# A change to a kernel

A Trainium2 kernel in Tile. Each change is traced through the code before it is run; then its result is given, and at the end why.

## The inputs

From the reference program:

~~~python
D_MODEL = 1024
BATCH = 1
SEQ = 256
DEPTH = 2
D_FF = 2816
CHUNK = 128
A_GROUPS = 8
A_GROUP_DIM = 128
A_WIDTH = A_GROUPS * A_GROUP_DIM
B_HEAD_DIM = 64
B_WIDTH = D_MODEL
B_HEADS = B_WIDTH // B_HEAD_DIM
DECAY_LORA = 64
AAA_LORA = 64
MV_LORA = 32
GATE_WIDTH = 2 * D_MODEL
SHIFT_WIDTH_FIRST = 3 * B_WIDTH + DECAY_LORA + AAA_LORA
SHIFT_WIDTH_REST = SHIFT_WIDTH_FIRST + MV_LORA
IN_WIDTH_FIRST = GATE_WIDTH + 2 * A_WIDTH + SHIFT_WIDTH_FIRST
IN_WIDTH_REST = GATE_WIDTH + 2 * A_WIDTH + SHIFT_WIDTH_REST
NORM_EPS = 1e-6
LN_EPS = 1e-5
GN_EPS = 64e-5
kernel_name = "hybrid_gmlp_rwkv7_macaron"
_first_inputs = setup_inputs
_narrow_inputs = setup_inputs
~~~

The reference program's inputs, by name, type and shape:

~~~text
x: float32 [1, 256, 1024]
w_in_first: float32 [1024, 7296]
mu_first: float32 [3200]
w_in_rest: float32 [1, 1024, 7328]
mu_rest: float32 [1, 3232]
rwkv_v0: float32 [1, 1024]
rwkv_v2: float32 [1, 32, 1024]
ffn1_norm: float32 [2, 1024]
ffn1_w_gu: float32 [2, 1024, 5632]
ffn1_w_down: float32 [2, 2816, 1024]
mix_norm: float32 [2, 1024]
sgu_ln_g: float32 [2, 1024]
sgu_ln_b: float32 [2, 1024]
sgu_w_s: float32 [2, 8, 128, 128]
sgu_b_s: float32 [2, 8, 128]
rwkv_w0: float32 [2, 1024]
rwkv_w2: float32 [2, 64, 1024]
rwkv_a0: float32 [2, 1024]
rwkv_a2: float32 [2, 64, 1024]
rwkv_k_k: float32 [2, 1024]
rwkv_k_a: float32 [2, 1024]
rwkv_r_k: float32 [2, 16, 64]
rwkv_gn_g: float32 [2, 1024]
rwkv_gn_b: float32 [2, 1024]
w_proj_a: float32 [2, 1024, 1024]
w_proj_b: float32 [2, 1024, 1024]
w_out: float32 [2, 1024, 1024]
ffn2_norm: float32 [2, 1024]
ffn2_w_gu: float32 [2, 1024, 5632]
ffn2_w_down: float32 [2, 2816, 1024]
final_norm: float32 [1024]
~~~

## The kernel

This version passes the check below. Parts that the changes do not touch are left out, as marked.

~~~python
import math
from contextlib import ExitStack
import concourse.bass as bass
import concourse.tile as tile
from concourse import mybir
from concourse.masks import make_identity
from concourse._compat import with_exitstack
F32 = mybir.dt.float32
F32R = mybir.dt.float32r
AF = mybir.ActivationFunctionType
ALU = mybir.AluOpType
AX = mybir.AxisListType
PSUM = bass.MemoryType.PSUM
P = 128
D = 1024
NK = D // P
NTB = 2
KAPPA = math.exp(-0.5)
NORM_EPS = 1e-6
LN_EPS = 1e-5
GN_EPS = 64e-5
RAW_BUFS = 3
HL_BUFS = 4
Z_BUFS = 10
W_BUFS = 19
LD_BUFS = 2
T_BUFS = 8
V_MU, V_MUT, V_MUV, V_A0, V_KK, V_KA, V_RK, V_GG, V_GB, V_BS, V_V0, V_N = (
    0, 24, 25, 26, 34, 42, 50, 58, 66, 74, 82, 90)
class Trunk:
    def __init__(self, ctx, tc, a, out):
# ... lines 32 to 34 left out
        pool = lambda name, bufs, **k: ctx.enter_context(tc.tile_pool(name=name, bufs=bufs, **k))
# ... lines 36 to 44 left out
    def nm(self, s):
        self.uid += 1
        return f"{s}_{self.uid}"
    def zt(self, shape, dt=F32):
        return self.zp.tile(shape, dt, tag="z", name=self.nm("z"))
    def wt(self, shape, dt=F32):
        return self.zp.tile(shape, dt, tag="w", name=self.nm("w"), bufs=W_BUFS)
    def ld(self, shape):
        return self.zp.tile(shape, F32, tag="ld", name=self.nm("ld"), bufs=LD_BUFS)
    def tt(self, shape, dt=F32):
        return self.tp.tile(shape, dt, tag="t", name=self.nm("t"))
    def st(self, shape, tag, bufs=None):
        return self.sp.tile(shape, F32, tag=tag, name=self.nm(tag), bufs=bufs)
    def gp(self):
        return self.gps.tile([P, 512], F32, tag="g", name=self.nm("g"))
    def mp(self):
        return self.mps.tile([P, 512], F32, tag="m", name=self.nm("m"))
    def ht(self, alloc=None):
        alloc = alloc or self.zt
        return [[alloc([P, 4, NTB * P], F32R) for _ in range(2)] for _ in range(2)]
    def first_consts(self):
        nc, cp = self.nc, self.cp
        self.ident = cp.tile([P, P], F32, name="ident")
        make_identity(nc, self.ident)
        self.mhalf = cp.tile([P, 1], F32, name="mhalf")
        nc.gpsimd.memset(self.mhalf, -0.5)
    def consts(self):
        nc, cp = self.nc, self.cp
        self.blk1 = cp.tile([P, P], F32, name="blk1")
# ... lines 74 to 79 left out
        self.tri2 = cp.tile([P, P], F32, name="tri2")
        nc.gpsimd.affine_select(out=self.tri2, in_=self.blk1, compare_op=ALU.is_ge, fill=0.0, base=0,
                                pattern=[[1, P]], channel_multiplier=-1)
        self.mask = cp.tile([P, P], F32, name="mask")
# ... lines 84 to 89 left out
        self.cent = cp.tile([P, P], F32, name="cent")
        nc.vector.scalar_tensor_tensor(self.cent, self.blk1, -1.0 / 64, self.ident, ALU.mult, ALU.add)
        self.vec, self.omm, self.omka, self.hka = [], [], [], []
    def layer_vectors(self, l):
        nc, a = self.nc, self.a
        rows = self.zt([P, P])
# ... lines 96 to 108 left out
        ps = self.mp()
        nc.tensor.transpose(ps[:, :P], rows, self.ident)
        vec = self.cp.tile([P, V_N], F32, name=f"vec{l}")
        nc.vector.tensor_copy(vec, ps[:, :V_N])
        omm = self.cp.tile([P, 26], F32, name=f"omm{l}")
        nc.vector.tensor_scalar(omm, vec[:, 0:26], -1.0, 1.0, ALU.mult, ALU.add)
        omka = self.cp.tile([P, 8], F32, name=f"omka{l}")
        nc.vector.tensor_scalar(omka, vec[:, V_KA:V_KA + 8], -0.5, 1.0, ALU.mult, ALU.add)
        hka = self.cp.tile([P, 8], F32, name=f"hka{l}")
# ... lines 118 to 124 left out
    def col_units(self, w, c0, n=512, nk=2):
        v = w[:, c0:c0 + n].rearrange("(k p) c -> p k c", p=P)
        return [(v[:, k:k + nk, :], nk, n) for k in range(0, w.shape[0] // P, nk)]
    def plan(self):
# ... lines 129 to 139 left out
        for l in range(self.depth):
            w_in = a["w_in_first"] if l == 0 else a["w_in_rest"][l - 1]
            def ffn(n):
                for c in self.gu_order:
                    u.extend(self.col_units(a[f"{n}_w_gu"][l], 512 * c))
                u.extend(self.col_units(a[f"{n}_w_down"][l], 0, 1024, 1))
            ffn("ffn1")
            G, U, V, R = 0, 2048, 3072, 4096
# ... lines 148 to 170 left out
    def pump(self):
        nc = self.nc
        with self.tc.high_priority(offset=2000):
            while self.n_load < min(len(self.units), self.n_used + RAW_BUFS + HL_BUFS - 1):
                ap, nk, n = self.units[self.n_load]
                t = self.wp.tile([P, nk, n], F32, tag="wr", name=self.nm("wr"), bufs=RAW_BUFS)
# ... lines 177 to 183 left out
    def emit_split(self):
        nc = self.nc
        ap, nk, n = self.units[self.n_split]
        raw = self.raw.pop(self.n_split)
        hi = self.wp.tile([P, nk, n], F32R, tag="wh", name=self.nm("wh"))
        lo = self.wp.tile([P, nk, n], F32R, tag="wl", name=self.nm("wl"))
        nc.scalar.copy(hi, raw)
        nc.vector.tensor_tensor(lo, raw, hi.bitcast(F32), ALU.subtract)
        self.split[self.n_split] = (hi, lo)
        self.n_split += 1
    def take(self):
        while self.n_split <= self.n_used:
            self.pump()
        r = self.split.pop(self.n_used)
        self.n_used += 1
        self.pump()
        return r
    def mm3(self, ps, xh, xl, wh, wl, first, last):
        mm = self.nc.tensor.matmul
        mm(ps, lhsT=xh, rhs=wh, start=first, stop=False)
        mm(ps, lhsT=xh, rhs=wl, start=False, stop=False)
        mm(ps, lhsT=xl, rhs=wh, start=False, stop=last)
    def chunk_a(self, x, token_first):
        xh, xl = x
        ps = [self.gp() for _ in range(NTB)]
        def go(tb, u, k0):
            hi, lo = u
            for k in range(2):
                kt = k0 + k
                ts = slice(tb * P, tb * P + P)
                self.mm3(ps[tb], xh[kt // 4][:, kt % 4, ts], xl[kt // 4][:, kt % 4, ts], hi[:, k, :], lo[:, k, :],
                         kt == 0, kt == NK - 1)
        if token_first:
            us = []
            for i in range(4):
                us.append(self.take())
                go(0, us[i], 2 * i)
            for i in range(4):
                go(1, us[i], 2 * i)
        else:
            for i in range(4):
                u = self.take()
                for tb in range(NTB):
                    go(tb, u, 2 * i)
        return ps
    def chunk_b(self, x):
        xh, xl = x
        ps = [self.gp().rearrange("p (i t) -> p i t", i=2) for _ in range(2)]
        mm = self.nc.tensor.matmul
# ... lines 233 to 245 left out
    def block_b(self, x):
        xh, xl = x
        ps = self.gp()[:, 0:256]
        hi, lo = self.take()
        mm = self.nc.tensor.matmul
        for kt in range(NK):
            mm(ps, lhsT=hi[:, kt, :], rhs=xh[kt // 4][:, kt % 4, :], start=kt == 0, stop=False)
            mm(ps, lhsT=hi[:, kt, :], rhs=xl[kt // 4][:, kt % 4, :], start=False, stop=False)
            mm(ps, lhsT=lo[:, kt, :], rhs=xh[kt // 4][:, kt % 4, :], start=False, stop=kt == NK - 1)
        return ps
    def transpose_split(self, src, xh, xl, tb):
        nc = self.nc
        n = src.shape[1] // P
        ps = self.mp()
        for i in range(n):
            nc.tensor.transpose(ps[:, i * P:(i + 1) * P], src[:, i * P:(i + 1) * P], self.ident)
        pv = ps.rearrange("p (k t) -> p k t", t=P)[:, :n, :]
        hi = xh[:, :n, tb * P:tb * P + P]
        lo = xl[:, :n, tb * P:tb * P + P]
        nc.scalar.copy(hi, pv)
        nc.vector.tensor_tensor(lo, pv, hi.bitcast(F32), ALU.subtract)
    def bcast(self, vec, alloc=None, queue=None):
        t = (alloc or self.ld)([P, D])
        (queue or self.nc.gpsimd).dma_start(t, vec.partition_broadcast(P))
        return t
    def norm_begin(self):
        self.ss = [self.st([P, 2], "ss") for _ in range(NTB)]
        self.h = [None] * NTB
    def norm_half(self, tb, j, g):
        nc = self.nc
        if j == 0:
            self.h[tb] = self.zt([P, D])
        js = slice(512 * j, 512 * j + 512)
        x = self.x[tb][:, js]
        nc.scalar.activation(self.tt([P, 512]), x, AF.Square, scale=1.0 / 32, accum_out=self.ss[tb][:, j:j + 1])
        nc.vector.tensor_tensor(self.h[tb][:, js], x, g[:, js], ALU.mult)
    def norm_scale(self, tb):
        nc, h = self.nc, self.h[tb]
        r = self.st([P, 1], "rs")
        nc.vector.tensor_scalar(r, self.ss[tb][:, 0:1], self.ss[tb][:, 1:2], NORM_EPS, ALU.add, ALU.add)
        nc.gpsimd.tensor_tensor(r, r, self.mhalf, ALU.pow)
        nc.vector.tensor_scalar(h[:, 0:512], h[:, 0:512], r, None, ALU.mult)
        nc.scalar.mul(h[:, 512:1024], h[:, 512:1024], r)
        return h
    def norm_finish(self, tb, xt):
        h = self.norm_scale(tb)
        for j in range(2):
            self.transpose_split(h[:, 512 * j:512 * j + 512], xt[0][j], xt[1][j], tb)
    def ffn(self, l, n, ht, before, after, aside=None):
        nc, dff = self.nc, self.dff
        nkd = dff // P
        gates = {}
        aT = []
        def put_act(t, k0, k1):
            aT.append((k0, k1, t))
        for ci, c in enumerate(self.gu_order):
            ps = self.chunk_a(ht, ci == 0)
            if ci == 2 and aside:
                aside()
            c0, c1 = 512 * c, 512 * c + 512
# ... lines 306 to 332 left out
        ps = [[self.gp() for _ in range(2)] for _ in range(NTB)]
        def go(tb, u, kt):
            hi, lo = u
            ts = slice(tb * P, tb * P + P)
            xh, xl = act[kt]
            for j in range(2):
                js = slice(512 * j, 512 * j + 512)
                self.mm3(ps[tb][j], xh[:, ts], xl[:, ts], hi[:, 0, js], lo[:, 0, js], kt == 0, kt == nkd - 1)
        tail = min(HL_BUFS, nkd)
# ... lines 342 to 353 left out
    def residual(self, tb, ps, scale, after):
        nc = self.nc
        if tb == 0:
            self.norm_begin()
        for j in range(2):
            s = self.x[tb][:, 512 * j:512 * j + 512]
            nc.vector.scalar_tensor_tensor(s, ps[j], scale, s, ALU.mult, ALU.add)
            self.norm_half(tb, j, self.g)
        self.save_x(tb)
        after(tb)
    def load_x(self, queues):
        self.x = [self.wt([P, D]) for _ in range(NTB)]
        for tb in range(NTB):
            queues[tb].dma_start(self.x[tb], self.xsrc[tb])
    def save_x(self, tb):
        if tb == 0:
            self.n_x += 1
        if self.n_x < 3 * self.depth:
            self.xsrc[tb] = self.xspill[self.n_x % 2][tb]
            self.nc.gpsimd.dma_start(self.xsrc[tb], self.x[tb])
    def sgu_weights(self, l):
# ... lines 375 to 380 left out
        for h in range(2):
            ps = self.mp()
            for i in range(4):
                nc.tensor.transpose(ps[:, i * P:(i + 1) * P], ws[:, 4 * h + i, :], self.ident)
            nc.scalar.copy(wsT[:, 4 * h:4 * h + 4, :].rearrange("p g t -> p (g t)"), ps)
        return wsT
    def sgu_v_half(self, st, j, ps):
        nc = self.nc
        if j == 0:
            st["v"], st["u"] = [], []
            st["s"] = [self.st([P, 2, 6], "bsv") for _ in range(NTB)]
        st["v"].append(self.zt([P, NTB, 512]))
        for tb in range(NTB):
            v = st["v"][j][:, tb, :]
            nc.scalar.activation(v, ps[tb], AF.Gelu_apprx_tanh)
            nc.vector.bn_stats(st["s"][tb][:, j, :], v)
    def sgu_v_norm(self, l, st):
# ... lines 398 to 400 left out
        for tb in range(NTB):
            mv = self.st([P, 2], "mv")
            nc.vector.bn_aggr(mv, st["s"][tb].rearrange("p a b -> p (a b)"))
            r = self.st([P, 1], "rs")
            nc.vector.tensor_scalar(r, mv[:, 1:2], LN_EPS, None, ALU.add)
            nc.gpsimd.tensor_tensor(r, r, self.mhalf, ALU.pow)
            for j in range(2):
                v = st["v"][j][:, tb, :]
                js = slice(512 * j, 512 * j + 512)
                nc.vector.tensor_scalar(v, v, mv[:, 0:1], r, ALU.subtract, ALU.mult)
                nc.vector.tensor_tensor(v, v, g[:, js], ALU.mult)
                nc.gpsimd.tensor_tensor(v, v, b[:, js], ALU.add)
    def sgu_u_half(self, st, ps):
        nc = self.nc
        u = self.zt([P, NTB, 512])
        st["u"].append(u)
        for tb in range(NTB):
            nc.scalar.activation(u[:, tb, :], ps[tb], AF.Gelu_apprx_tanh)
    def sgu_mix(self, l, st):
        nc = self.nc
        wsT = st["wsT"]
        yT = [[], []]
        bs = self.vec[l][:, V_BS:V_BS + 8]
        for j in range(2):
            for p in range(2):
                yT[p].append(self.zt([P, 4, NTB * P], F32R))
            for tb in range(NTB):
                ps = self.mp()
                for i in range(4):
                    nc.tensor.matmul(ps[:, i * P:(i + 1) * P], lhsT=wsT[:, 4 * j + i, :],
                                     rhs=st["v"][j][:, tb, i * P:(i + 1) * P], start=True, stop=True)
                for i in range(4):
                    g = 4 * j + i
                    u = st["u"][j][:, tb, i * P:(i + 1) * P]
                    nc.vector.scalar_tensor_tensor(u, ps[:, i * P:(i + 1) * P], bs[:, g:g + 1], u, ALU.add, ALU.mult)
                self.transpose_split(st["u"][j][:, tb, :], yT[0][j], yT[1][j], tb)
        return yT
    def shift(self, l, o, ps, col, rows=slice(0, P)):
        nc = self.nc
        nc.scalar.mul(o, ps, self.omm[l][rows, col:col + 1])
        nc.vector.scalar_tensor_tensor(o[:, 1:256], ps[:, 0:255], self.vec[l][rows, col:col + 1], o[:, 1:256],
                                       ALU.mult, ALU.add)
    def rwkv_tail(self, l, ht, st):
        nc = self.nc
        ps = self.block_b(ht)
# ... lines 446 to 451 left out
        if l:
            ps = self.block_b(ht)
            self.shift(l, wd[96:128, :], ps[96:128, :], V_MUV, slice(96, 128))
        st["ec"] = self.st([P, 8, 4], "ec", 1)
    def rwkv_cols(self, l, ht, j, g):
        ps = self.chunk_b(ht)
        o = (self.zt if g else self.wt)([P, 4, 256])
        for i in range(4):
            self.shift(l, o[:, i, :], ps[i // 2][:, i % 2, :], V_MU + 8 * j + 4 * g + i)
        return o
    def rwkv_rates(self, l, g, st, gr):
        nc, a = self.nc, self.a
        V = self.vec[l]
        mm = nc.tensor.matmul
        k_, v_ = gr["k"], gr["v"]
        TTm = nc.vector.tensor_tensor
        gs = slice(512 * g, 512 * g + 512)
        lw = self.ld([P, 2, 512])
        nc.gpsimd.dma_start(lw[0:64, 0, :], a["rwkv_w2"][l][:, gs])
        nc.gpsimd.dma_start(lw[64:65, 0, :], a["rwkv_w0"][l].rearrange("(o d) -> o d", o=1)[:, gs])
        nc.gpsimd.dma_start(lw[64:128, 1, :], a["rwkv_a2"][l][:, gs])
        if l:
            nc.gpsimd.dma_start(lw[96:128, 0, :], a["rwkv_v2"][l - 1][:, gs])
        pn = self.mp().rearrange("p (b h) -> p b h", h=8)[:, 0:NTB, :]
        for q in range(2):
            sq = self.tt([P, 2, 256])
            for i in range(2):
                c = V_KK + 4 * g + 2 * q + i
                nc.scalar.activation(sq[:, i, :], k_[:, 2 * q + i, :], AF.Square, scale=V[:, c:c + 1])
                for tb in range(NTB):
                    h = 4 * q + 2 * i
                    mm(pn[:, tb, h:h + 2], lhsT=sq[:, i, tb * P:tb * P + P], rhs=self.blk1[:, 0:P:64],
                       start=True, stop=True)
        rn = self.st([P, NTB, 8], "rn", 2)
        nc.vector.tensor_scalar(rn, pn, 1e-24, None, ALU.max)
        nc.gpsimd.tensor_tensor(rn, rn, self.mhalf.rearrange("p (a b) -> p a b", b=1).broadcast_to([P, NTB, 8]),
                                ALU.pow)
        gr["rn"] = rn
        sg = self.wt([P, NTB, 512])
        for tb in range(NTB):
            ps = self.mp()
            mm(ps, lhsT=st["wd"][0:65, tb * P:tb * P + P], rhs=lw[0:65, 0, :], start=True, stop=True)
            nc.scalar.activation(sg[:, tb, :], ps, AF.Tanh, scale=0.5)
            nc.vector.tensor_scalar(sg[:, tb, :], sg[:, tb, :], 0.5, 0.5, ALU.mult, ALU.add)
        gr["sg"] = sg
        gr["at"] = []
        for q in range(2):
            hp0 = 4 * g + 2 * q
            ps = self.mp().rearrange("p (i t) -> p i t", i=2)
            at = self.tt([P, 2, 256])
            for i in range(2):
                hs = slice((2 * q + i) * P, (2 * q + i) * P + P)
                mm(ps[:, i, :], lhsT=lw[64:128, 1, hs], rhs=st["ad"][64:128, :], start=True, stop=True)
                nc.scalar.activation(at[:, i, :], ps[:, i, :], AF.Tanh, scale=0.5,
                                     bias=V[:, V_A0 + hp0 + i:V_A0 + hp0 + i + 1])
            gr["at"].append(at)
        for q in range(2 if l else 0):
            hp0 = 4 * g + 2 * q
            v2 = v_[:, 2 * q:2 * q + 2, :]
            ps = self.mp().rearrange("p (i t) -> p i t", i=2)
            vm = self.tt([P, 2, 256])
            for i in range(2):
                hs = slice((2 * q + i) * P, (2 * q + i) * P + P)
                mm(ps[:, i, :], lhsT=lw[96:128, 0, hs], rhs=st["wd"][96:128, :], start=True, stop=True,
                   tile_position=(96, 0))
                nc.scalar.activation(vm[:, i, :], ps[:, i, :], AF.Tanh, scale=0.5,
                                     bias=V[:, V_V0 + hp0 + i:V_V0 + hp0 + i + 1])
            d = self.tt([P, 2, 256])
            nc.gpsimd.dma_start(d, self.vspill[g][:, 2 * q:2 * q + 2, :])
            TTm(d, d, v2, ALU.subtract)
            nc.vector.scalar_tensor_tensor(d, vm, 1.0, d, ALU.add, ALU.mult)
            nc.vector.scalar_tensor_tensor(v2, d, 0.5, v2, ALU.mult, ALU.add)
        if l == 0 and self.depth > 1:
            nc.gpsimd.dma_start(self.vspill[g], v_)
    def rwkv_pairs(self, l, g, st, gr):
        nc = self.nc
        V = self.vec[l]
        mm = nc.tensor.matmul
        TTm = nc.vector.tensor_tensor
        c8 = lambda t: t.rearrange("p i (c s) -> p (i c) s", s=64)
        jb, jk = g, 1 - g
        for q in range(2):
            hp0 = 4 * g + 2 * q
            k2, r2 = (gr[n][:, 2 * q:2 * q + 2, :] for n in ("k", "r"))
            at, rn = gr["at"][q], gr["rn"]
            ps = self.mp().rearrange("p (i t) -> p i t", i=2)
            for i in range(2):
                hs = slice((2 * q + i) * P, (2 * q + i) * P + P)
                for tb in range(NTB):
                    mm(ps[:, i, tb * P:tb * P + P], lhsT=gr["sg"][:, tb, hs], rhs=self.tri2, start=True, stop=True)
            E, Ei = self.tt([P, 2, 256]), self.tt([P, 2, 256])
            nc.scalar.activation(E, ps, AF.Exp, scale=-KAPPA)
            nc.scalar.activation(Ei, ps, AF.Exp, scale=KAPPA)
            nc.gpsimd.tensor_copy(st["ec"][:, hp0:hp0 + 2, :],
                                  E.rearrange("p i (c s) -> p i c s", s=64)[:, :, :, 63])
            rx = self.tt([P, NTB, 4, 64])
            for tb in range(NTB):
                nc.scalar.copy(rx[:, tb], rn[:, tb, 4 * q:4 * q + 4].rearrange("p (h o) -> p h o", o=1)
                               .broadcast_to([P, 4, 64]))
            kk = self.tt([P, 2, 256])
            ps = self.mp().rearrange("p (i t) -> p i t", i=2)
            for i in range(2):
                for tb in range(NTB):
                    mm(ps[:, i, tb * P:tb * P + P], lhsT=rx[:, tb, 2 * i:2 * i + 2, :].rearrange("p h c -> p (h c)"),
                       rhs=self.ident, start=True, stop=True)
                nc.vector.scalar_tensor_tensor(kk[:, i, :], k2[:, i, :], V[:, V_KK + hp0 + i:V_KK + hp0 + i + 1],
                                               ps[:, i, :], ALU.mult, ALU.mult)
            KR = self.wt([P, 2, 4, 2, 64])
            KR8 = KR.rearrange("p i c j s -> p (i c) j s")
            nc.gpsimd.tensor_copy(KR8[:, :, 0, 0:1], c8(kk)[:, :, 0:1])
            TTm(KR8[:, :, 0, 1:64], c8(kk)[:, :, 1:64], c8(E)[:, :, 0:63], ALU.mult)
            TTm(KR8[:, :, 1, :], c8(r2), c8(E), ALU.mult)
            bk = self.wt([P, 2, 4, 2, 64])
            bk8 = bk.rearrange("p i c j s -> p (i c) j s")
            nc.vector.scalar_tensor_tensor(kk, at, 1.0, kk, ALU.add, ALU.mult)
            nc.vector.scalar_tensor_tensor(bk8[:, :, jb, :], c8(kk), -0.5, c8(Ei), ALU.mult, ALU.mult)
            for i in range(2):
                c = hp0 + i
                nc.scalar.activation(at[:, i, :], at[:, i, :], AF.Identity, bias=self.omka[l][:, c:c + 1],
                                     scale=self.hka[l][:, c:c + 1])
            TTm(at, at, k2, ALU.mult)
            TTm(bk8[:, :, jk, :], c8(at), c8(Ei), ALU.mult)
            for i in range(2):
                G = self.wt([P, 8, P])
                ps2 = [self.mp().rearrange("p (u t) -> p u t", t=P) for _ in range(2)]
                for c in range(4):
                    for par in range(2):
                        rs = slice(64 * par, 64 * par + 64)
                        mm(ps2[par][:, c, :], lhsT=bk[rs, i, c, :, :].rearrange("p j s -> p (j s)"),
                           rhs=KR[rs, i, c, :, :].rearrange("p j s -> p (j s)"), start=True, stop=True)
                for par in range(2):
                    TTm(G[:, 4 * par:4 * par + 4, :], ps2[par],
                        self.mask.rearrange("p (o t) -> p o t", o=1).broadcast_to([P, 4, P]), ALU.mult)
                gr["G"].append(G)
            BK = self.zp.tile([P, 2, 3, P], F32, tag="bk", name=self.nm("bk"), bufs=4)
            for i in range(2):
                ps = self.mp().rearrange("p (c k) -> p c k", k=P)
                for c in range(3):
                    nc.tensor.transpose(ps[:, c, :], bk[:, i, c, :, :].rearrange("p j s -> p (j s)"), self.ident)
                nc.vector.tensor_copy(BK[:, i, :, :], ps[:, 0:3, :])
            gr["KR"].append(KR)
            gr["BK"].append(BK)
    def rwkv_values(self, l, g, gr):
        nc = self.nc
        V = self.vec[l]
        mm = nc.tensor.matmul
        jk = 1 - g
        for q in range(2):
            r2, v2 = (gr[n][:, 2 * q:2 * q + 2, :] for n in ("r", "v"))
            VS = self.wt([P, 2, 4, P])
            ps = self.mp().rearrange("p (i b k) -> p i b k", i=2, k=P)
            for i in range(2):
                for tb in range(NTB):
                    mm(ps[:, i, tb, :], lhsT=v2[:, i, tb * P:tb * P + P], rhs=self.cent, start=True, stop=True)
            for h in range(2):
                nc.vector.tensor_copy(VS[64 * jk:64 * jk + 64, :, h::2, :], ps[64 * h:64 * h + 64])
            gr["VS"].append(VS)
            at = gr["at"][q]
            for i in range(2):
                c = V_RK + 4 * g + 2 * q + i
                nc.vector.scalar_tensor_tensor(at[:, i, :], r2[:, i, :], V[:, c:c + 1], at[:, i, :],
                                               ALU.mult, ALU.mult)
            ps = self.mp()
            mm(ps, lhsT=self.blk1, rhs=at.rearrange("p i t -> p (i t)"), start=True, stop=True)
            nc.vector.tensor_tensor(at, ps.rearrange("p (i t) -> p i t", i=2), v2, ALU.mult)
            nc.gpsimd.dma_start(self.bspill[g][:, 2 * q:2 * q + 2, :], at)
    def rwkv_inverse(self, grs):
        nc = self.nc
        TTm = nc.vector.tensor_tensor
        flat = lambda t: t.rearrange("p a b -> p (a b)")
        bx = self.wt([P, 32, 32])
        for g in range(2):
            for i in range(4):
                for b in range(2):
                    rs = slice(64 * g + 32 * b, 64 * g + 32 * b + 32)
                    nc.scalar.copy(bx[rs, :, 8 * i:8 * i + 8].rearrange("p t u -> p u t"),
                                   grs[g]["G"][i][rs, :, 32 * b:32 * b + 32])
        bl = self.wt([P, 32, 32])
        nc.vector.transpose(flat(bl), flat(bx))
        T = self.wt([P, 32, 32])
        nc.gpsimd.memset(T, 1.0)
        nc.gpsimd.affine_select(out=T, in_=T, compare_op=ALU.is_equal, fill=0.0, base=0,
                                pattern=[[1, 32], [-1, 32]], channel_multiplier=0)
        for s in range(31):
            n, m = 31 - s, s + 1
            tmp = self.st([P, 256], "nr", 1)[:, :n * m].rearrange("p (a b) -> p a b", b=m)
            TTm(tmp, bl[:, s + 1:32, s:s + 1].broadcast_to([P, n, m]),
                T[:, s:s + 1, 0:m].broadcast_to([P, n, m]), ALU.mult)
            TTm(T[:, s + 1:32, 0:m], T[:, s + 1:32, 0:m], tmp, ALU.add)
        Tt, Tn = bx, bl
        nc.vector.transpose(flat(Tt), flat(T))
        nc.vector.transpose(Tn, T.rearrange("p t s -> p s t"))
        pb = T
        for h in range(2):
            ps = [self.mp().rearrange("p (u s) -> p u s", s=32) for _ in range(2)]
            for u in range(16 * h, 16 * h + 16):
                for g in range(2):
                    r0, r1 = slice(64 * g, 64 * g + 32), slice(64 * g + 32, 64 * g + 64)
                    nc.tensor.matmul(ps[g][r1, u - 16 * h, :], lhsT=grs[g]["G"][u // 8][r0, u % 8, 32:64],
                                     rhs=Tn[r0, :, u], start=True, stop=True, tile_position=(64 * g, 64 * g + 32))
            for g in range(2):
                r1 = slice(64 * g + 32, 64 * g + 64)
                nc.scalar.copy(pb[r1, 16 * h:16 * h + 16, :], ps[g][r1])
        for h in range(2):
            ps = [self.mp().rearrange("p (u s) -> p u s", s=32) for _ in range(2)]
            for u in range(16 * h, 16 * h + 16):
                for g in range(2):
                    r0, r1 = slice(64 * g, 64 * g + 32), slice(64 * g + 32, 64 * g + 64)
                    nc.tensor.matmul(ps[g][r0, u - 16 * h, :], lhsT=pb[r1, u, :], rhs=Tt[r1, :, u],
                                     start=True, stop=True, tile_position=(64 * g + 32, 64 * g))
            for g in range(2):
                r0 = slice(64 * g, 64 * g + 32)
                for i in range(2 * h, 2 * h + 2):
                    nc.scalar.copy(grs[g]["G"][i][r0, :, 32:64], ps[g][r0, 8 * (i - 2 * h):8 * (i - 2 * h) + 8, :])
        for g in range(2):
            for i in range(4):
                for b in range(2):
                    rs = slice(64 * g + 32 * b, 64 * g + 32 * b + 32)
                    nc.scalar.copy(grs[g]["G"][i][rs, :, 32 * b:32 * b + 32],
                                   Tt[rs, :, 8 * i:8 * i + 8].rearrange("p t u -> p u t"))
    def rwkv_chain(self, st, grs, out):
        nc = self.nc
        mm = nc.tensor.matmul
        TTm = nc.vector.tensor_tensor
        Sd, Sc = [None, None], [None, None]
        for c in range(4):
            Sd_old = list(Sd)
            R = [None, None]
            ps2 = [self.mp() for _ in range(2)]
            for h in range(8):
                for g, gr in enumerate(grs):
                    rb, rk = slice(64 * g, 64 * g + 64), slice(64 - 64 * g, 128 - 64 * g)
                    i, par = h // 2, h % 2
                    mm(ps2[g][rb, 64 * h:64 * h + 64], lhsT=gr["G"][i][rk, 4 * par + c, 0:64],
                       rhs=gr["VS"][i // 2][rk, i % 2, c, 64 * par:64 * par + 64], start=h == 0, stop=c == 0,
                       skip_group_check=True)
            for g, gr in enumerate(grs):
                rb = slice(64 * g, 64 * g + 64)
                for i in range(4 if c else 0):
                    mm(ps2[g][rb, P * i:P * i + P], lhsT=gr["KR"][i // 2][:, i % 2, c, 0, :], rhs=Sd[g][:, i, :],
                       start=False, stop=True, skip_group_check=True)
                R[g] = self.tt([P, 512])
                nc.scalar.copy(R[g][rb, :], ps2[g][rb, :])
            ps2 = [self.mp() for _ in range(2)]
            for h in range(8):
                for g, gr in enumerate(grs):
                    rb = slice(64 * g, 64 * g + 64)
                    i, par = h // 2, h % 2
                    mm(ps2[g][rb, 64 * h:64 * h + 64], lhsT=gr["G"][i][rb, 4 * par + c, 0:64],
                       rhs=R[g][rb, 64 * h:64 * h + 64], start=True, stop=True)
            for g, gr in enumerate(grs):
                rb = slice(64 * g, 64 * g + 64)
                for q in range(2):
                    nc.scalar.copy(gr["VS"][q][rb, :, c, :],
                                   ps2[g][rb, 256 * q:256 * q + 256].rearrange("p (i k) -> p i k", i=2))
            for g, gr in enumerate(grs):
                if c == 3:
                    break
                ps = self.mp().rearrange("p (i v) -> p i v", v=64)[:, 0:4, :]
                for h in range(8):
                    i, par = h // 2, h % 2
                    hs = slice(64 * par, 64 * par + 64)
                    mm(ps[hs, i, :], lhsT=gr["BK"][i // 2][:, i % 2, c, hs], rhs=gr["VS"][i // 2][:, i % 2, c, hs],
                       start=True, stop=True)
                ec = st["ec"][:, 4 * g:4 * g + 4, c:c + 1].broadcast_to([P, 4, 64])
                old, new = Sc[g], self.st([P, 4, 64], "state", 4)
                if old is None:
                    TTm(new, ps, ec, ALU.mult)
                else:
                    TTm(new, ps, old, ALU.add)
                    TTm(new, new, ec, ALU.mult)
                Sc[g] = new
                Sd[g] = self.tt([P, 4, P])
                nc.gpsimd.memset(Sd[g], 0.0)
                nc.vector.tensor_copy(Sd[g][0:64, :, 0:64], new[0:64])
                nc.scalar.copy(Sd[g][64:128, :, 64:128], new[64:128])
            for g, gr in enumerate(grs):
                rows = slice(64 * (c % 2), 64 * (c % 2) + 64)
                ps = self.mp()
                for h in range(8):
                    i, par = h // 2, h % 2
                    hs = slice(64 * par, 64 * par + 64)
                    mm(ps[rows, 64 * h:64 * h + 64], lhsT=gr["G"][i][:, 4 * par + c, 64:128],
                       rhs=gr["VS"][i // 2][:, i % 2, c, hs], start=h == 0, stop=c == 0, skip_group_check=True)
                if c:
                    for i in range(4):
                        mm(ps[rows, P * i:P * i + P], lhsT=gr["KR"][i // 2][:, i % 2, c, 1, :], rhs=Sd_old[g][:, i, :],
                           start=False, stop=True, skip_group_check=True)
                for q in range(2):
                    nc.scalar.copy(gr["VS"][q][rows, :, c - c % 2, :],
                                   ps[rows, 256 * q:256 * q + 256].rearrange("p (i k) -> p i k", i=2))
            if c >= 2:
                for g in range(2):
                    out(g, c - 2)
    def rwkv_out(self, l, g, tb, gr, yT):
        nc = self.nc
        TTm = nc.vector.tensor_tensor
        V = self.vec[l]
        ts = slice(tb * P, tb * P + P)
        bv = self.tt([P, 4, P])
        nc.gpsimd.dma_start(bv, self.bspill[g][:, :, ts])
        ys = [gr["VS"][q][:, :, 2 * tb, :].rearrange("p i (h v) -> p i h v", v=64) for q in range(2)]
        sq = self.tt([P, 8, 64])
        for q in range(2):
            nc.scalar.activation(sq[:, 4 * q:4 * q + 4, :].rearrange("p (i h) v -> p i h v", h=2), ys[q], AF.Square)
        v = self.st([P, 8], "gv")
        nc.vector.tensor_reduce(v, sq, AX.X, ALU.add)
        nc.gpsimd.tensor_scalar(v, v, 1.0 / 64, GN_EPS, ALU.mult, ALU.add)
        nc.gpsimd.tensor_tensor(v, v, self.mhalf.broadcast_to([P, 8]), ALU.pow)
        y = sq
        for q in range(2):
            TTm(y[:, 4 * q:4 * q + 4, :].rearrange("p (i h) v -> p i h v", h=2), ys[q],
                v[:, 4 * q:4 * q + 4].rearrange("p (i h o) -> p i h o", h=2, o=1).broadcast_to([P, 2, 2, 64]), ALU.mult)
        y2 = y.rearrange("p h v -> p (h v)")
        ps = self.mp().rearrange("p (i t) -> p i t", t=P)
        for i in range(4):
            nc.tensor.transpose(ps[:, i, :], y2[:, i * P:(i + 1) * P], self.ident)
        z = self.tt([P, 4, P])
        for i in range(4):
            c = 4 * g + i
            nc.scalar.activation(z[:, i, :], ps[:, i, :], AF.Identity, bias=V[:, V_GB + c:V_GB + c + 1],
                                 scale=V[:, V_GG + c:V_GG + c + 1])
        TTm(z, z, bv, ALU.add)
        hi, lo = yT[0][g][:, :, ts], yT[1][g][:, :, ts]
        nc.scalar.copy(hi, z)
        TTm(lo, z, hi.bitcast(F32), ALU.subtract)
    def mixers(self, l, ht, before, after):
        nc = self.nc
        sg, rw = {}, {}
        grs = [dict(KR=[], BK=[], VS=[], G=[]) for _ in range(2)]
        self.sgu_v_half(sg, 0, self.chunk_a(ht, True))
        self.rwkv_tail(l, ht, rw)
        for g in range(2):
            for j, n in ((1, "k"), (0, "r"), (2, "v")):
                grs[g][n] = self.rwkv_cols(l, ht, j, g)
            self.rwkv_rates(l, g, rw, grs[g])
            self.rwkv_pairs(l, g, rw, grs[g])
            if g == 0:
                self.rwkv_values(l, 0, grs[0])
        self.sgu_v_half(sg, 1, self.chunk_a(ht, False))
        for j in range(2):
            self.sgu_u_half(sg, self.chunk_a(ht, False))
        self.sgu_v_norm(l, sg)
        sg["wsT"] = self.sgu_weights(l)
        yaT = self.sgu_mix(l, sg)
        with self.tc.high_priority(offset=0):
            self.rwkv_inverse(grs)
        self.rwkv_values(l, 1, grs[1])
        ybT = self.ht(self.wt)
        self.rwkv_chain(rw, grs, lambda g, tb: self.rwkv_out(l, g, tb, grs[g], ybT))
        m = self.gate(ht)
        for j in range(2):
            ps = self.chunk_a(yaT, False)
            for tb in range(NTB):
                nc.vector.scalar_tensor_tensor(m[j][:, tb, :], m[j][:, tb, :], 1.0, ps[tb], ALU.add, ALU.mult)
        gb = self.gate(ht)
        before()
        mT = [[], []]
        for j in range(2):
            ps = self.chunk_a(ybT, j == 0)
            for p in range(2):
                mT[p].append(self.zt([P, 4, NTB * P], F32R))
            for tb in range(NTB):
                nc.vector.scalar_tensor_tensor(gb[j][:, tb, :], gb[j][:, tb, :], 1.0, ps[tb], ALU.add, ALU.mult)
                nc.vector.tensor_tensor(m[j][:, tb, :], m[j][:, tb, :], gb[j][:, tb, :], ALU.add)
                self.transpose_split(m[j][:, tb, :], mT[0][j], mT[1][j], tb)
        ps = [self.chunk_a(mT, True) for _ in range(2)]
        for tb in range(NTB):
            self.residual(tb, [ps[0][tb], ps[1][tb]], 0.5, after)
    def gate(self, ht):
        t = []
        for j in range(2):
            ps = self.chunk_a(ht, False)
            t.append(self.zt([P, NTB, 512]))
            for tb in range(NTB):
                self.nc.scalar.activation(t[j][:, tb, :], ps[tb], AF.Tanh, scale=0.5)
        return t
    def build(self):
        nc, a = self.nc, self.a
        xin = a["x"].rearrange("b s d -> (b s) d")
        self.xsrc = [xin[tb * P:tb * P + P, :] for tb in range(NTB)]
        self.n_x = 0
        dram = lambda name, shape: self.dp.tile(shape, F32, name=name)
        self.xspill = [[dram(f"xspill{i}{tb}", [P, D]) for tb in range(NTB)] for i in range(2)]
        self.vspill = [dram(f"vspill{g}", [P, 4, 256]) for g in range(2)]
        self.bspill = [dram(f"bspill{g}", [P, 4, 256]) for g in range(2)]
        self.plan()
        state = {}
        def before(vec):
            def f(first=False):
                if first:
                    self.load_x((nc.sync, nc.scalar))
                self.g = self.bcast(vec, self.wt, nc.sync if first else nc.gpsimd)
                state["ht"] = None
                if not first:
                    self.load_x((nc.gpsimd, nc.gpsimd))
            return f
        def after(tb):
            if state["ht"] is None:
                state["ht"] = self.ht()
            self.norm_finish(tb, state["ht"])
        def last(tb):
            h = self.norm_scale(tb)
            for j in range(2):
                nc.sync.dma_start(self.out[tb * P:tb * P + P, 512 * j:512 * j + 512], h[:, 512 * j:512 * j + 512])
        with self.tc.high_priority(offset=8000):
            before(a["ffn1_norm"][0])(True)
            self.first_consts()
            self.norm_begin()
# ... lines 861 to 865 left out
        def tables():
            self.consts()
            for l in range(self.depth):
                self.layer_vectors(l)
        for l in range(self.depth):
            self.ffn(l, "ffn1", state["ht"], before(a["mix_norm"][l]), after, None if l else tables)
            self.mixers(l, state["ht"], before(a["ffn2_norm"][l]), after)
            if l + 1 < self.depth:
                self.ffn(l, "ffn2", state["ht"], before(a["ffn1_norm"][l + 1]), after)
            else:
                self.ffn(l, "ffn2", state["ht"], before(a["final_norm"]), last)
@with_exitstack
def trunk_kernel(ctx: ExitStack, tc: tile.TileContext, names, aps, out):
    Trunk(ctx, tc, dict(zip(names, aps)), out).build()
_INS = ["x", "w_in_first", "mu_first", "w_in_rest", "mu_rest", "rwkv_v0", "rwkv_v2", "ffn1_norm", "ffn1_w_gu",
# ... lines 881 to 883 left out
def kernel(**inputs):
# ... lines 885 to 888 left out
    from concourse.bass_utils import run_bass_kernel_spmd as _run
    nc = _bacc.Bacc("TRN2", target_bir_lowering=False, num_devices=1)
    arrays, args = {}, []
    for name in _INS:
        arr = _np.ascontiguousarray(inputs[name])
        arrays[f"in_{name}_dram"] = arr
        args.append(nc.dram_tensor(f"in_{name}_dram", arr.shape, _mybir.dt.from_np(arr.dtype),
                                   kind="ExternalInput").ap())
    b, s, d = inputs["x"].shape
    out = nc.dram_tensor("out_0_dram", (b * s, d), _mybir.dt.float32, kind="ExternalOutput").ap()
    with _tile.TileContext(nc) as tc:
        trunk_kernel(tc, _INS, args, out)
    r = _run(nc, [arrays], core_ids=[0])
    return r.results[0]["out_0_dram"].reshape(b, s, d)
~~~

## The check

Each version is built for the chip and then run in the instruction-level simulator with its race detector on. The run must end, and the outputs must be finite and agree with the reference within bounds. A version can fail by a data race, a semaphore race, a deadlock, NaN or inf, wrong values, a read of memory that it has not written, or a refusal by the build. The simulator fills memory that was never written with NaN and refuses most reads of bytes that still belong to an earlier tile. Tile gives a tile its slot at its first write; tiles of one tag take their slots in the order in which the code first writes them, while other ready work may be reordered; a deadlock over slots is found when the kernel is built.

## Change 1, to the kernel above

~~~diff
--- before.py
+++ after.py
@@ -673,100 +673,91 @@
         nc = self.nc
         mm = nc.tensor.matmul
         TTm = nc.vector.tensor_tensor
-        Sd, Sc = [None, None], [None, None]
+        heads = [(i, par) for i in range(4) for par in range(2)]
+        S = [[None, None] for _ in range(4)]
+        rows = lambda b: slice(64 * b, 64 * b + 64)
+        two = lambda n: [self.mp().rearrange("p (i v) -> p i v", v=64)[:, 0:n, :] for _ in range(2)]
         for c in range(4):
-            Sd_old = list(Sd)
-            R = [None, None]
-            ps2 = [self.mp() for _ in range(2)]
-            for h in range(8):
+            ps = two(4)
+            for i, par in heads:
                 for g, gr in enumerate(grs):
-                    rb, rk = slice(64 * g, 64 * g + 64), slice(64 - 64 * g, 128 - 64 * g)
-                    i, par = h // 2, h % 2
-                    mm(ps2[g][rb, 64 * h:64 * h + 64], lhsT=gr["G"][i][rk, 4 * par + c, 0:64],
-                       rhs=gr["VS"][i // 2][rk, i % 2, c, 64 * par:64 * par + 64], start=h == 0, stop=c == 0,
+                    mm(ps[par][rows(g), i, :], lhsT=gr["G"][i][rows(1 - g), 4 * par + c, 0:64],
+                       rhs=gr["VS"][i // 2][rows(1 - g), i % 2, c, rows(par)], start=i == 0, stop=c == 0,
                        skip_group_check=True)
+            for i in range(4 if c else 0):
+                for g, gr in enumerate(grs):
+                    for par in range(2):
+                        mm(ps[par][rows(g), i, :], lhsT=gr["KR"][i // 2][rows(par), i % 2, c, 0, :],
+                           rhs=S[c][g][rows(par), i, :], start=False, stop=True, skip_group_check=True)
+            R = self.tt([P, 2, 4, 64])
+            for par in range(2):
+                nc.scalar.copy(R[:, par], ps[par])
+            ps = [self.mp() for _ in range(2)]
+            for i, par in heads:
+                for g, gr in enumerate(grs):
+                    h = 2 * i + par
+                    mm(ps[g][rows(g), 64 * h:64 * h + 64], lhsT=gr["G"][i][rows(g), 4 * par + c, 0:64],
+                       rhs=R[rows(g), par, i, :], start=True, stop=True)
             for g, gr in enumerate(grs):
-                rb = slice(64 * g, 64 * g + 64)
-                for i in range(4 if c else 0):
-                    mm(ps2[g][rb, P * i:P * i + P], lhsT=gr["KR"][i // 2][:, i % 2, c, 0, :], rhs=Sd[g][:, i, :],
-                       start=False, stop=True, skip_group_check=True)
-                R[g] = self.tt([P, 512])
-                nc.scalar.copy(R[g][rb, :], ps2[g][rb, :])
-            ps2 = [self.mp() for _ in range(2)]
-            for h in range(8):
-                for g, gr in enumerate(grs):
-                    rb = slice(64 * g, 64 * g + 64)
-                    i, par = h // 2, h % 2
-                    mm(ps2[g][rb, 64 * h:64 * h + 64], lhsT=gr["G"][i][rb, 4 * par + c, 0:64],
-                       rhs=R[g][rb, 64 * h:64 * h + 64], start=True, stop=True)
-            for g, gr in enumerate(grs):
-                rb = slice(64 * g, 64 * g + 64)
                 for q in range(2):
-                    nc.scalar.copy(gr["VS"][q][rb, :, c, :],
-                                   ps2[g][rb, 256 * q:256 * q + 256].rearrange("p (i k) -> p i k", i=2))
+                    nc.scalar.copy(gr["VS"][q][rows(g), :, c, :],
+                                   ps[g][rows(g), 256 * q:256 * q + 256].rearrange("p (i k) -> p i k", i=2))
             for g, gr in enumerate(grs):
                 if c == 3:
                     break
                 ps = self.mp().rearrange("p (i v) -> p i v", v=64)[:, 0:4, :]
-                for h in range(8):
-                    i, par = h // 2, h % 2
-                    hs = slice(64 * par, 64 * par + 64)
-                    mm(ps[hs, i, :], lhsT=gr["BK"][i // 2][:, i % 2, c, hs], rhs=gr["VS"][i // 2][:, i % 2, c, hs],
-                       start=True, stop=True)
+                for i, par in heads:
+                    mm(ps[rows(par), i, :], lhsT=gr["BK"][i // 2][:, i % 2, c, rows(par)],
+                       rhs=gr["VS"][i // 2][:, i % 2, c, rows(par)], start=True, stop=True)
                 ec = st["ec"][:, 4 * g:4 * g + 4, c:c + 1].broadcast_to([P, 4, 64])
-                old, new = Sc[g], self.st([P, 4, 64], "state", 4)
-                if old is None:
+                new = self.st([P, 4, 64], "state", 4)
+                if c:
+                    TTm(new, ps, S[c][g], ALU.add)
+                    TTm(new, new, ec, ALU.mult)
+                else:
                     TTm(new, ps, ec, ALU.mult)
-                else:
-                    TTm(new, ps, old, ALU.add)
-                    TTm(new, new, ec, ALU.mult)
-                Sc[g] = new
-                Sd[g] = self.tt([P, 4, P])
-                nc.gpsimd.memset(Sd[g], 0.0)
-                nc.vector.tensor_copy(Sd[g][0:64, :, 0:64], new[0:64])
-                nc.scalar.copy(Sd[g][64:128, :, 64:128], new[64:128])
-            for g, gr in enumerate(grs):
-                rows = slice(64 * (c % 2), 64 * (c % 2) + 64)
-                ps = self.mp()
-                for h in range(8):
-                    i, par = h // 2, h % 2
-                    hs = slice(64 * par, 64 * par + 64)
-                    mm(ps[rows, 64 * h:64 * h + 64], lhsT=gr["G"][i][:, 4 * par + c, 64:128],
-                       rhs=gr["VS"][i // 2][:, i % 2, c, hs], start=h == 0, stop=c == 0, skip_group_check=True)
-                if c:
-                    for i in range(4):
-                        mm(ps[rows, P * i:P * i + P], lhsT=gr["KR"][i // 2][:, i % 2, c, 1, :], rhs=Sd_old[g][:, i, :],
-                           start=False, stop=True, skip_group_check=True)
-                for q in range(2):
-                    nc.scalar.copy(gr["VS"][q][rows, :, c - c % 2, :],
-                                   ps[rows, 256 * q:256 * q + 256].rearrange("p (i k) -> p i k", i=2))
-            if c >= 2:
-                for g in range(2):
-                    out(g, c - 2)
-    def rwkv_out(self, l, g, tb, gr, yT):
+                S[c + 1][g] = new
+            if c % 2 == 0:
+                continue
+            ps = two(8)
+            for i, par in heads:
+                for g, gr in enumerate(grs):
+                    for b in range(2):
+                        mm(ps[par][rows(b), 4 * g + i, :], lhsT=gr["G"][i][:, 4 * par + c - 1 + b, 64:128],
+                           rhs=gr["VS"][i // 2][:, i % 2, c - 1 + b, rows(par)], start=i == 0 and g == 0,
+                           stop=c - 1 + b == 0, skip_group_check=True)
+            for i in range(4):
+                for g, gr in enumerate(grs):
+                    for b in range(2):
+                        for par in range(2):
+                            if c - 1 + b:
+                                mm(ps[par][rows(b), 4 * g + i, :], lhsT=gr["KR"][i // 2][rows(par), i % 2, c - 1 + b, 1, :],
+                                   rhs=S[c - 1 + b][g][rows(par), i, :], start=False, stop=True, skip_group_check=True)
+            for g in range(2):
+                y = self.tt([P, 4, 2, 64])
+                for par in range(2):
+                    nc.scalar.copy(y[:, :, par, :], ps[par][:, 4 * g:4 * g + 4, :])
+                out(g, c // 2, y)
+    def rwkv_out(self, l, g, tb, y, yT):
         nc = self.nc
         TTm = nc.vector.tensor_tensor
         V = self.vec[l]
         ts = slice(tb * P, tb * P + P)
         bv = self.tt([P, 4, P])
         nc.gpsimd.dma_start(bv, self.bspill[g][:, :, ts])
-        ys = [gr["VS"][q][:, :, 2 * tb, :].rearrange("p i (h v) -> p i h v", v=64) for q in range(2)]
+        y = y.rearrange("p i h v -> p (i h) v")
         sq = self.tt([P, 8, 64])
-        for q in range(2):
-            nc.scalar.activation(sq[:, 4 * q:4 * q + 4, :].rearrange("p (i h) v -> p i h v", h=2), ys[q], AF.Square)
+        nc.scalar.activation(sq, y, AF.Square)
         v = self.st([P, 8], "gv")
         nc.vector.tensor_reduce(v, sq, AX.X, ALU.add)
         nc.gpsimd.tensor_scalar(v, v, 1.0 / 64, GN_EPS, ALU.mult, ALU.add)
         nc.gpsimd.tensor_tensor(v, v, self.mhalf.broadcast_to([P, 8]), ALU.pow)
-        y = sq
-        for q in range(2):
-            TTm(y[:, 4 * q:4 * q + 4, :].rearrange("p (i h) v -> p i h v", h=2), ys[q],
-                v[:, 4 * q:4 * q + 4].rearrange("p (i h o) -> p i h o", h=2, o=1).broadcast_to([P, 2, 2, 64]), ALU.mult)
+        TTm(y, y, v.rearrange("p (h o) -> p h o", o=1).broadcast_to([P, 8, 64]), ALU.mult)
         y2 = y.rearrange("p h v -> p (h v)")
         ps = self.mp().rearrange("p (i t) -> p i t", t=P)
         for i in range(4):
             nc.tensor.transpose(ps[:, i, :], y2[:, i * P:(i + 1) * P], self.ident)
-        z = self.tt([P, 4, P])
+        z = sq.rearrange("p h v -> p (h v)").rearrange("p (i t) -> p i t", t=P)
         for i in range(4):
             c = 4 * g + i
             nc.scalar.activation(z[:, i, :], ps[:, i, :], AF.Identity, bias=V[:, V_GB + c:V_GB + c + 1],
@@ -798,7 +789,7 @@
             self.rwkv_inverse(grs)
         self.rwkv_values(l, 1, grs[1])
         ybT = self.ht(self.wt)
-        self.rwkv_chain(rw, grs, lambda g, tb: self.rwkv_out(l, g, tb, grs[g], ybT))
+        self.rwkv_chain(rw, grs, lambda g, tb, y: self.rwkv_out(l, g, tb, y, ybT))
         m = self.gate(ht)
         for j in range(2):
             ps = self.chunk_a(yaT, False)
~~~

### Trace

**1. The hunks.**
- `rwkv_chain` head: `Sd`, `Sc` become `S[c][g]`; helpers `heads`, `rows`, `two` are added.
- First stage: two `m` PSUM tiles are indexed by `par` instead of `g`; the `KR` matmuls contract 64 partitions against `S`; one `t` tile `R` of `[P, 2, 4, 64]`.
- Second stage and state: `R` is re-indexed; the `Sd` memset and copies go; the state is stored in `S[c + 1][g]`.
- Output stage: it runs for odd `c`, in `two(8)`, and is copied into a `t` tile `y` instead of `VS`.
- `rwkv_out`: takes `y`, scales it in place, `z` aliases `sq`.
- `mixers`: the lambda passes `y`.

**2. Indices and slots of `S`.** `S[c + 1][g] = new` runs for c = 0, 1, 2 and fills `S[1..3]`, inside four entries. `S[0]` stays `None`. Its reads are shut out by `range(4 if c else 0)`, `if c:` and `if c - 1 + b:`. Tag `state` has 4 slots. `S[1]` takes two at c = 0 and `S[2]` two at c = 1. `S[3]` at c = 2 needs the slots of `S[1]`, whose last reader is the c = 1 output stage (b = 1), written earlier in the code. `S[2]` and `S[3]` are both live through c = 3, which is four slots, and `break` stops any further allocation. No cycle arises on this tag.

**3. Arithmetic of the 64-row `KR` matmuls.** The old `Sd` was block-diagonal: `new[0:64]` in columns 0:64, `new[64:128]` in columns 64:128. Head `par` therefore received `KR[rows(par)].T @ new[rows(par), i]`, which the new line computes directly. Both operands start at partition `64*par`, are fp32 in SBUF, and the output is 64 by 64. `R[rows(g), par, i, :]` holds what old column block `h = 2*i + par` held. The values are the same.

**4. Start flags, first stage.** The Trainium skill, "PSUM — Partial Sum Buffer", states that a start clears the written bits of the whole bank on the quadrants that the matmul writes. `start=i == 0` fires once for each (par, g): bank `ps[par]`, partitions `rows(g)`. g = 0 covers quadrants 0-1 and g = 1 covers quadrants 2-3, so neither clears the other. Trips i = 1..3 overwrite columns 64..255, and the `KR` matmuls add onto set bits. `nc.scalar.copy(R[:, par], ps[par])` reads 128 partitions by 256 columns, all of them written.

**5. Which array rows feed each bank in the first stage?** The row tile follows the start partition of `lhsT` and `rhs`, here `rows(1 - g)`. For c = 0:
- i = 0, par = 0, g = 0: rows 64-127 into `ps[0][0:64]`.
- i = 0, par = 0, g = 1: rows 0-63 into `ps[0][64:128]`.
- i = 0, par = 1: the same two row tiles, into `ps[1]`.
- i = 1, i = 2 and i = 3 repeat the pattern at columns 64, 128 and 192.

Two consecutive matmuls from different row tiles now write one bank. The old code sent them to `ps2[0]` and `ps2[1]`, one row tile for each bank. The same page gives the vendor's rule that different row tiles cannot access one bank at the same time and that software must synchronise them. It reports the measured error for one bank and quadrant. At c = 0 the pair shares the bank but not the quadrant, so it breaks the vendor's rule and lies outside the measured case.

**6. Does c ≥ 1 reach the same quadrant?** The `KR` loop writes `ps[par][rows(g), i, :]` from `rows(par)`; the `G` loop wrote the same bytes from `rows(1 - g)`.
- par = 0, g = 0: `G` from rows 64-127, `KR` from rows 0-63, different tiles.
- par = 1, g = 0: both from rows 64-127.
- par = 0, g = 1: both from rows 0-63.
- par = 1, g = 1: `G` from rows 0-63, `KR` from rows 64-127, different tiles.

At c = 1 the `G` matmul (3, 0, g = 0) writes `ps[0][0:64]`, and four instructions later `KR` (i = 0, g = 0, par = 0) writes that bank and those quadrants from the other row tile. The last `G` matmul writes `ps[1][64:128]` from rows 0-63, and four instructions later `KR` writes there from rows 64-127. The old `KR` matmul spanned all 128 rows.

**7. What orders these pairs?** They are TensorE instructions, for which Tile supplies queue order only. The Trainium skill, "TensorE: Matmul & The Clock Gate", says matmuls start and end in program order, but that those in distinct row groups run concurrently, starting a few nanoseconds apart. Start order therefore does not keep their writes apart in time. At c = 0 all operands (`G`, `VS`) come from earlier phases, so no data wait has to fall between g = 0 and g = 1. At c = 1 the first `KR` matmul waits for `S[1]`, but that wait refers to VectorE and says nothing about the completion of the preceding `G` matmuls. No printed line puts a wait between the two row tiles.

**8. Second stage and state.** `ps[g]` is fed only from `rows(g)`: one row tile for each bank, `start=True, stop=True` on disjoint columns. The state matmuls contract 128 partitions. `TTm(new, ps, S[c][g], ALU.add)` has one PSUM input. The removed memset and copies carried only the waits for `Sd`; the matmuls now depend on `new` itself.

**9. Output stage.** `two(8)` spans 8 × 64 × 4 = 2048 bytes, exactly one bank. `start=i == 0 and g == 0` fires once for each (par, b), on quadrants `rows(b)`; blocks 1..7 overwrite. At c = 1 chunks 0 and 1 are read, at c = 3 chunks 2 and 3. Both halves of `VS` exist by then: `rows(1 - g)` from `rwkv_values`, `rows(g)` from the second-stage copy. `VS` is no longer overwritten. The `G` matmuls use 128 rows, and the 64-row `KR` matmuls into `ps[par]` all come from `rows(par)`, so this stage keeps one 64-row tile for each bank. The copies fill `y[:, :, par, :]` for both `par`, in the old order (i, par, v), and `c // 2` gives tb = 0, 1.

**10. `rwkv_out` and slots.** `sq` is read by `tensor_reduce` and later rewritten as `z`; `y` is squared and then scaled in place by a `v` derived from that square. Both are accesses to single tiles that Tile tracks. `y`, `bv` and `sq` take three of the 8 `t` slots for each call, and two `Sd` tiles for each of the chunks c = 0, 1, 2 are gone. At g = 0 the tiles `ps[0]` and `ps[1]` stay live while `rwkv_out` takes a third `m` tile; the size of that pool is set in `__init__`, which is left out.

**11. Weighing.** Values, start flags, first writes and `state` slots check out. The fault found is in the first stage: matmuls from two row tiles write one PSUM bank with nothing but queue order between them. It is met on the first two matmuls at c = 0 at bank level and from c = 1 on the same quadrants, and it follows from program order on every schedule. A slot deadlock on `m` rests on an unseen line and ranks below it. The forecast is a PSUM bank conflict reported as a data race in `rwkv_chain`.

Verdict before the run: it fails with a data race (chance of passing: 24 in 100).

### Result

The version failed with a data race.

~~~text
PsumBankConflict: PSUM bank conflict (core 0): PE WRITE(m_661_3685) and the earlier PE WRITE(m_661_3685) both use PSUM bank 6, partitions 0-31, and nothing orders them: the earlier instruction is PE instruction #2231 and engine PE is only synchronized with PE instructions through #2210. PSUM collision: two Tensor Engine matmuls from different row tiles (stationary operands at SBUF partitions 64 and 0, tiling mode 64x64) write the same PSUM bank quadrant (partitions 0-63 and 0-63) without ordering. The PE array runs different row tiles of one tiling mode concurrently; on trn2 this is NRT error 1004 (PSUM_COLLISION) at 4 or more fp32 columns per matmul and silently wrong sums at 1-2 columns.
Prior Instruction I-3699 :  PE Matmult out=[dt.float32@m_661_3685_set+192:[[512, 64], [1, 64]]] in=[dt.float32@w_439_2375_set+66176:[[1024, 64], [1, 64]], dt.float32@w_430_2337_set+65664:[[1024, 64], [1, 64]]] start_tensor_calc=False stop_tensor_calc=False tile_size=(64, 64) tile_position=(64, 0) 
Current Instruction I-3703 :  PE Matmult wait:S[DVE_49]>=411 out=[dt.float32@m_661_3685_set:[[512, 64], [1, 64]]] in=[dt.float32@state_658_3672_set:[[256, 64], [1, 64]], dt.float32@w_408_2244_set+128:[[1024, 64], [1, 64]]] start_tensor_calc=False stop_tensor_calc=True tile_size=(64, 64) tile_position=(0, 0) 
~~~

## Trying a fix

Step 6 found it: I-3699 is the `G` matmul (3, 0, g = 0), offset 192, position (64, 0). I-3703 is `KR` with i = g = par = 0, position (0, 0). Repair must keep `G` in banks by `g`, `KR` by `par`, and add them outside PSUM.

~~~diff
--- before.py
+++ after.py
@@ -679,18 +679,21 @@
         two = lambda n: [self.mp().rearrange("p (i v) -> p i v", v=64)[:, 0:n, :] for _ in range(2)]
         for c in range(4):
-            ps = two(4)
+            ps = [self.mp().rearrange("p (q i v) -> p q i v", q=2, v=64) for _ in range(2)]
             for i, par in heads:
                 for g, gr in enumerate(grs):
-                    mm(ps[par][rows(g), i, :], lhsT=gr["G"][i][rows(1 - g), 4 * par + c, 0:64],
-                       rhs=gr["VS"][i // 2][rows(1 - g), i % 2, c, rows(par)], start=i == 0, stop=c == 0,
-                       skip_group_check=True)
-            for i in range(4 if c else 0):
-                for g, gr in enumerate(grs):
-                    for par in range(2):
-                        mm(ps[par][rows(g), i, :], lhsT=gr["KR"][i // 2][rows(par), i % 2, c, 0, :],
-                           rhs=S[c][g][rows(par), i, :], start=False, stop=True, skip_group_check=True)
+                    mm(ps[g][rows(g), par, i, :], lhsT=gr["G"][i][rows(1 - g), 4 * par + c, 0:64],
+                       rhs=gr["VS"][i // 2][rows(1 - g), i % 2, c, rows(par)], start=True, stop=True)
             R = self.tt([P, 2, 4, 64])
-            for par in range(2):
-                nc.scalar.copy(R[:, par], ps[par])
+            for g in range(2):
+                nc.scalar.copy(R[rows(g)], ps[g][rows(g)])
+            if c:
+                ps = two(4)
+                for i in range(4):
+                    for g, gr in enumerate(grs):
+                        for par in range(2):
+                            mm(ps[par][rows(g), i, :], lhsT=gr["KR"][i // 2][rows(par), i % 2, c, 0, :],
+                               rhs=S[c][g][rows(par), i, :], start=True, stop=True)
+                for par in range(2):
+                    TTm(R[:, par], R[:, par], ps[par], ALU.add)
             ps = [self.mp() for _ in range(2)]
             for i, par in heads:
~~~

Each `G` bank is now fed only from `rows(1 - g)` and each `KR` bank only from `rows(par)`; a reused slot waits for the copies or adds that drained it. The add has one PSUM input, and `R` is fully written first. Two more `m` tiles are taken per chunk from c = 1, so a slot deadlock on the unseen pool size and an unseen conflict between 128-row and 64-row matmuls in the output stage remain, both unlikely. Chance of passing: 82 in 100.

The patched version passed the check.

The pass confirms that both conflicts of step 6 are gone, on `ps[0]` and `ps[1]`, and that the `m` slots suffice; it was not run on a chip. The patch cures the fault. It gives up accumulation in PSUM in the first stage, with two more `m` tiles and two adds for each chunk from c = 1. "Repair must keep `G` in banks by `g`" is false: a wait on the `G` matmuls before `KR` would also do.

## Why change 1 failed

The rule, given in the message and in the Trainium skill, "PSUM — Partial Sum Buffer": row tiles of one tiling mode must not write one bank and quadrant unordered. Before the change, each `ps2[g]` took `G` from one row tile, and the `KR` matmul spanned 128 rows, so it was no second 64x64 row tile. By the same page, at 64 columns a chip would raise error 1004 if the writes overlap (not run).

The trace in hindsight. The forecast was right. Step 6 decided it: it named the reported pair, four instructions apart, and step 7 held that the VectorE wait does not cover it.

Step 11 overreaches in counting "the first two matmuls at c = 0 at bank level" as the fault: that pair does share a bank, but on different quadrants, and the first conflict that the check reports is at c = 1. The vendor rule of step 5 speaks of the bank, the message of the quadrant; the chip case is not run, and the patched version no longer has the pair. "On every schedule" is not shown either: the failing run gives one schedule.

Step 10 left the `m` pool open because `__init__` is left out. Both versions built, so no slot deadlock arose, even with the patched version's extra tiles.

To carry over. When a change makes matmuls of fewer than 128 rows write a shared PSUM tile, as when a 128-row matmul is cut into 64-row ones, list for each bank and quadrant the start partition of every writer's `lhsT`. Where they differ between matmuls of one tiling mode, give each row tile its own PSUM tile and add outside PSUM whatever has to be summed, or check that a wait on something produced after the earlier matmul has finished, or an explicit drain, stands before the later one, since queue order alone does not separate row tiles of one tiling mode.
